# A change to a kernel

A Trainium2 kernel in Tile. Each change is traced through the code before it is run; then its result is given, and at the end why.

## The inputs

From the reference program:

~~~python
D_MODEL = 1024
BATCH = 1
SEQ = 256
DEPTH = 2
HEAD_DIM = 64
N_HEADS = D_MODEL // HEAD_DIM
N_SB_HEADS = N_HEADS // 2
N_MOBA_HEADS = N_HEADS - N_SB_HEADS
N_FOX_HEADS = N_HEADS
Q_BLOCK = 128
MOBA_BLOCK = 256
MOBA_TOPK = 3
ROPE_THETA = 10000.0
MEM_LEN = 256
XA_HEADS = 4
XA_HEAD_DIM = 64
XA_DIM = XA_HEADS * XA_HEAD_DIM
D_FF = 2816
CONV_WIDTH = 3
RMS_EPS = 1e-6
NEG_INF = -1e9
N_EVEN = (DEPTH + 1) // 2
N_ODD = DEPTH // 2
kernel_name = "hybrid_stickbreak_moba_fox_convffn"
_drawn_inputs = setup_inputs
def setup_inputs(seed: int = 0) -> dict:
    key = jax.random.key(seed)
    ks = jax.random.split(key, 24)
    nrm = lambda k, shape, s: jax.random.normal(k, shape, jnp.float32) * s
    D = D_MODEL
    positions = jnp.broadcast_to(jnp.arange(SEQ, dtype=jnp.int32)[None, :], (BATCH, SEQ))
    fox_b_f = (jnp.broadcast_to(jnp.linspace(1.0, 4.0, N_FOX_HEADS, dtype=jnp.float32), (N_ODD, N_FOX_HEADS))
               + nrm(ks[9], (N_ODD, N_FOX_HEADS), 0.1))
    return {
        "x": nrm(ks[0], (BATCH, SEQ, D), 1.0),
        "mem": nrm(ks[1], (BATCH, MEM_LEN, D), 1.0),
        "positions": positions,
        "norm_mix_g": 1.0 + nrm(ks[2], (DEPTH, D), 0.02),
        "norm_xa_g": 1.0 + nrm(ks[3], (DEPTH, D), 0.02),
        "norm_mem_g": 1.0 + nrm(ks[4], (DEPTH, D), 0.02),
        "norm_ffn_g": 1.0 + nrm(ks[5], (DEPTH, D), 0.02),
        "ab_w_in": nrm(ks[6], (N_EVEN, D, 3 * D), D ** -0.5),
        "ab_w_out": nrm(ks[7], (N_EVEN, D, D), D ** -0.5),
        "fox_w_in": nrm(ks[8], (N_ODD, D, 3 * D + N_FOX_HEADS), D ** -0.5),
        "fox_b_f": fox_b_f,
        "fox_w_out": nrm(ks[10], (N_ODD, D, D), D ** -0.5),
        "xa_w_q": nrm(ks[11], (DEPTH, D, XA_DIM), D ** -0.5),
        "xa_w_kv": nrm(ks[12], (DEPTH, D, 2 * XA_DIM), D ** -0.5),
        "xa_w_out": nrm(ks[13], (DEPTH, XA_DIM, D), XA_DIM ** -0.5),
        "ffn_w_up": nrm(ks[14], (DEPTH, D, 2 * D_FF), D ** -0.5),
        "ffn_conv_w": nrm(ks[15], (DEPTH, CONV_WIDTH, 2 * D_FF), CONV_WIDTH ** -0.5),
        "ffn_conv_b": nrm(ks[16], (DEPTH, 2 * D_FF), 0.02),
        "ffn_w_down": nrm(ks[17], (DEPTH, D_FF, D), D_FF ** -0.5),
        "final_norm_g": 1.0 + nrm(ks[18], (D,), 0.02),
    }
def setup_inputs(seed=0):
    import zlib
    import numpy as np
    out = dict(_drawn_inputs(seed))
    spreads = {}
    factors = {'norm_mix_g': 3.379,
     'norm_xa_g': 8.0,
     'norm_mem_g': 8.0,
     'norm_ffn_g': 2.732,
     'ffn_conv_b': 2.902,
     'final_norm_g': 2.9}
    for name, (base, spread) in spreads.items():
        noise = np.random.default_rng([zlib.crc32(name.encode()), seed]).standard_normal(out[name].shape)
        drawn = base * np.exp(spread * noise) if base else spread * noise
        out[name] = __import__('jax').numpy.asarray(drawn.astype(out[name].dtype))
    for name, factor in factors.items():
        out[name] = (out[name] * factor).astype(out[name].dtype)
    return out
~~~

## The kernel

This version passes the check below.

~~~python
from contextlib import ExitStack
import numpy as np
import concourse.bass as bass
import concourse.tile as tile
from concourse import mybir
from concourse._compat import with_exitstack
F32 = mybir.dt.float32
F32R = mybir.dt.float32r
BF16 = mybir.dt.bfloat16
I32 = mybir.dt.int32
AF = mybir.ActivationFunctionType
ALU = mybir.AluOpType
AX = mybir.AxisListType
P = 128
T = 256
D = 1024
KD = D // P
DH = 64
DFF = 2816
KF = DFF // P
BLK = 1024
EPS = 1e-6
SCALE = DH ** -0.5
MASKED = -1e30
G_MIX, G_XA, G_MEM, G_FFN, G_FIN = 0, 16, 32, 48, 64
C_CONV = 72
C_BF = C_CONV + 2 * 4 * 2 * KF
C_FREQ = C_BF + 1
N_SMALL = C_FREQ + 1
K_ID, K_TRI, K_NONE, K_ONE, K_ROT, K_MASK = 0, 128, 256, 384, 512, 640
N_CONST = 640 + 384
DOWN = ((0, 8), (8, 15), (15, 22))
TWO_PI = 6.283185307179586
MAGIC = 12582912.0
def _pieces():
    rest, out = TWO_PI, []
    for bits in (8, 8, 8, 24):
        e = int(np.floor(np.log2(rest)))
        q = 2.0 ** (e - bits + 1)
        c = float(np.floor(rest / q) * q)
        out.append(c)
        rest -= c
    return out
class Block:
    def __init__(self, hi, lo):
        self.hi = hi
        self.lo = lo
@with_exitstack
def trunk(ctx: ExitStack, tc: tile.TileContext, a: dict, out: bass.AP):
    nc = tc.nc
    pool = lambda name, bufs=1, **kw: ctx.enter_context(tc.tile_pool(name=name, bufs=bufs, **kw))
    cst = pool("cst")
    wraw = pool("wraw", 7)
    wsp = pool("wsp", 5)
    act = pool("act", 1)
    tmp = pool("tmp", 2)
    psA = pool("psA", 3, space=bass.MemoryType.PSUM)
    psS = pool("psS", 2, space=bass.MemoryType.PSUM)
    psT = pool("psT", 2, space=bass.MemoryType.PSUM)
    psM = pool("psM", 1, space=bass.MemoryType.PSUM)
    def bank(pl, tag, width=512):
        return pl.tile([P, 512], F32, tag=tag, name=tag)[:, :width]
    def block(src, cols=BLK):
        raw = wraw.tile([P, BLK], F32, tag="raw", name="raw")
        hi = wsp.tile([P, BLK], F32R, tag="whi", name="whi")
        lo = wsp.tile([P, BLK], F32R, tag="wlo", name="wlo")
        s = slice(0, cols)
        nc.sync.dma_start(raw[:, s], src)
        nc.scalar.activation(hi[:, s], raw[:, s], AF.Copy)
        nc.vector.tensor_sub(lo[:, s], raw[:, s], hi[:, s].bitcast(F32))
        return Block(hi, lo)
    xT = [act.tile([P, T], F32, tag=f"h{k}", name=f"h{k}") for k in range(KD)]
    for k in range(KD):
        nc.sync.dma_start(xT[k], a["x"][:, k * T:(k + 1) * T])
    small = cst.tile([P, N_SMALL], F32, name="small")
    nc.sync.dma_start(small, a["small"])
    const = cst.tile([P, N_CONST], F32, name="const")
    ident = const[:, K_ID:K_ID + P]
    tri = const[:, K_TRI:K_TRI + P]
    negones = const[:, K_NONE:K_NONE + P]
    ones = const[:, K_ONE:K_ONE + P]
    rot = const[:, K_ROT:K_ROT + P]
    cmask = const[:, K_MASK:K_MASK + 384]
    half = cst.tile([P, 2], F32, name="half")
    nc.gpsimd.memset(half, -0.5)
    def col(c):
        return small[:, c:c + 1]
    def split_ps(ps, hi, lo):
        nc.scalar.activation(hi, ps, AF.Copy)
        nc.vector.tensor_sub(lo, ps, hi.bitcast(F32))
    def split_scaled(src, g, hi, lo):
        nc.scalar.activation(hi, src, AF.Copy, scale=g)
        nc.vector.scalar_tensor_tensor(lo, src, g, hi.bitcast(F32), op0=ALU.mult, op1=ALU.subtract)
    class Stats:
        def __init__(self):
            self.acc = None
            self.n = 0
        def add(self, h):
            sq = tmp.tile([P, T], F32, tag="sq", name="sq", bufs=3)
            nc.scalar.activation(sq, h, AF.Square)
            self.n += 1
            if self.n == KD:
                self.last = sq
            elif self.acc is None:
                self.acc = sq
            else:
                nc.gpsimd.tensor_tensor(sq, sq, self.acc, op=ALU.add)
                self.acc = sq
        def finish(self, row=True, keep=""):
            ps = bank(psM, "misc")
            for t in range(2):
                s = slice(t * P, (t + 1) * P)
                nc.tensor.matmul(ps[:, 2 * t:2 * t + 1], self.acc[:, s], ones[:, 0:1], start=True, stop=False)
                nc.tensor.matmul(ps[:, 2 * t:2 * t + 1], self.last[:, s], ones[:, 0:1], start=False, stop=True)
            ms = tmp.tile([P, 2], F32, tag="ms", name="ms")
            nc.vector.tensor_scalar(ms, ps[:, 0:4:2], 1.0 / D, EPS, op0=ALU.mult, op1=ALU.add)
            r = act.tile([P, 2], F32, tag="rcol" + keep, name="rcol", bufs=1 if keep else 2)
            nc.gpsimd.tensor_tensor(r, ms, half, op=ALU.pow)
            dg = tmp.tile([P, T], F32, tag="diag", name="diag", bufs=1)
            for t in range(2):
                nc.vector.tensor_scalar(dg[:, t * P:(t + 1) * P], ident, r[:, t:t + 1], None, op0=ALU.mult)
            pb = bank(psM, "misc")
            nc.tensor.matmul(pb[:, :T], ones, dg, start=True, stop=True)
            rb = act.tile([P, T], F32, tag="rrow" + keep, name="rrow", bufs=1 if keep else 2)
            nc.scalar.copy(rb, pb[:, :T])
            return r, rb
    def normed(h, g0, tag, stats=None):
        hs, ls = [], []
        for k in range(KD):
            hi = act.tile([P, T], F32R, tag=tag + "h", name=tag + "h", bufs=NB[tag])
            lo = act.tile([P, T], F32R, tag=tag + "l", name=tag + "l", bufs=NB[tag])
            split_scaled(h[k], col(g0 + k), hi, lo)
            hs.append(hi)
            ls.append(lo)
        return hs, ls
    NB = {"x": 8, "g": 22}
    def proj(b, off, xs, k0=0, ps=None, first=True, last=True, m=P):
        xh, xl = xs
        ps = bank(psA, "acc", T) if ps is None else ps
        n = len(xh)
        for k in range(n):
            s = slice(off + k * m, off + k * m + m)
            nc.tensor.matmul(ps[:m], b.hi[:, s], xh[k], start=first and k == 0, stop=False)
            nc.tensor.matmul(ps[:m], b.hi[:, s], xl[k], start=False, stop=False)
            nc.tensor.matmul(ps[:m], b.lo[:, s], xh[k], start=False, stop=last and k == n - 1)
        return ps
    def proj_nat(bs, xs, t):
        xh, xl = xs
        ps = bank(psA, "acc", T)
        s = slice(t * P, (t + 1) * P)
        for k in range(KD):
            b = bs[k // 4]
            w = slice((k % 4) * T, (k % 4 + 1) * T)
            nc.tensor.matmul(ps, xh[k][:, s], b.hi[:, w], start=k == 0, stop=False)
            nc.tensor.matmul(ps, xh[k][:, s], b.lo[:, w], start=False, stop=False)
            nc.tensor.matmul(ps, xl[k][:, s], b.hi[:, w], start=False, stop=k == KD - 1)
        return ps
    def head_out(po, hb, v, vc, pt):
        nc.tensor.matmul(po[hb:hb + DH, 0:T], v[0][:, vc:vc + DH], pt[:, 0:T], start=True, stop=False)
        nc.tensor.matmul(po[hb:hb + DH, P:T], v[1][:, vc:vc + DH], pt[:, T:T + P], start=False, stop=True)
    def pair_split(po):
        oh = act.tile([P, T], F32R, tag="gh", name="oh", bufs=NB["g"])
        ol = act.tile([P, T], F32R, tag="gl", name="ol", bufs=NB["g"])
        split_ps(po, oh, ol)
        return oh, ol
    def stick_scores(q, k, hb):
        h = slice(hb, hb + DH)
        z = bank(psS, "sc", 384)
        nc.tensor.matmul(z[:, 0:T], k[h, 0:P], q[h, 0:T], start=True, stop=True)
        nc.tensor.matmul(z[:, T:384], k[h, P:T], q[h, P:T], start=False, stop=True, skip_group_check=True)
        e = tmp.tile([P, 384], F32, tag="s1", name="s1")
        nc.scalar.activation(e, z, AF.Abs)
        nc.scalar.activation(e, e, AF.Exp, scale=-1.0)
        nc.scalar.activation(e, e, AF.Ln, bias=1.0)
        sp = tmp.tile([P, 384], F32, tag="s2", name="s2")
        nc.vector.scalar_tensor_tensor(sp, z, 0.0, e, op0=ALU.max, op1=ALU.add)
        for c in (0, T):
            nc.gpsimd.affine_select(sp[:, c:c + P], sp[:, c:c + P], [[1, P]], ALU.is_gt, 0.0,
                                    base=0, channel_multiplier=-1)
        acc = dict(start=False, stop=True, skip_group_check=True)
        nc.tensor.matmul(z[:, 0:T], tri, sp[:, 0:T], **acc)
        nc.tensor.matmul(z[:, T:384], tri, sp[:, T:384], **acc)
        nc.tensor.matmul(z[:, P:T], negones, sp[:, T:384], **acc)
        pt = tmp.tile([P, 384], F32, tag="pt", name="pt", bufs=3)
        nc.scalar.activation(pt, z, AF.Exp)
        for c in (0, T):
            nc.gpsimd.affine_select(pt[:, c:c + P], pt[:, c:c + P], [[1, P]], ALU.is_gt, 0.0,
                                    base=0, channel_multiplier=-1)
        return pt
    def soft_scores(q, k, hb, decay=None):
        h = slice(hb, hb + DH)
        s = bank(psS, "sc", 384)
        for c, qs, n in ((P, slice(P, T), T), (0, slice(0, P), P)):
            d = s[:, c:c + n]
            nc.tensor.matmul(d, q[h, qs], k[h, 0:n], start=c > 0, stop=decay is None, skip_group_check=True)
            if decay is not None:
                nc.tensor.matmul(d, decay[0][:, qs], decay[1][:, 0:n], start=False, stop=True, skip_group_check=True)
        p = tmp.tile([P, 384], F32, tag="s1", name="s1")
        mx = tmp.tile([P, 2], F32, tag="mx", name="mx")
        sm = tmp.tile([P, 2], F32, tag="sm", name="sm")
        cut = (slice(0, P), slice(P, 384))
        for i, c in enumerate(cut):
            nc.vector.tensor_tensor_reduce(p[:, c], s[:, c], cmask[:, c], 1.0, -3.0e38, op0=ALU.add, op1=ALU.max,
                                           accum_out=mx[:, i:i + 1])
        nc.vector.tensor_scalar(mx, mx, -1.0, None, op0=ALU.mult)
        for i, c in enumerate(cut):
            nc.scalar.activation(p[:, c], p[:, c], AF.Exp, bias=mx[:, i:i + 1], accum_out=sm[:, i:i + 1])
        nc.vector.reciprocal(sm, sm)
        for i, c in enumerate(cut):
            nc.vector.tensor_scalar(p[:, c], p[:, c], sm[:, i:i + 1], None, op0=ALU.mult)
        ps = bank(psT, "tr", 384)
        for c in (0, P, T):
            nc.tensor.transpose(ps[:, c:c + P], p[:, c:c + P], ident)
        pt = tmp.tile([P, 384], F32, tag="pt", name="pt", bufs=3)
        nc.scalar.copy(pt, ps)
        return pt
    def rope_tables():
        pi = act.tile([P, T], I32, tag="gh", name="ropei", bufs=NB["g"])
        nc.sync.dma_start(pi, a["positions"].partition_broadcast(P))
        f = lambda n: act.tile([P, T], F32, tag="gh", name=n, bufs=NB["g"])
        ang, kk, kh, kp = f("ra"), f("rk"), f("rh"), f("rp")
        eng = nc.gpsimd
        eng.tensor_copy(ang, pi)
        eng.tensor_scalar(ang, ang, col(C_FREQ), None, op0=ALU.mult)
        c = _pieces()
        def reduce(parts):
            eng.tensor_scalar(kk, ang, 1.0 / TWO_PI, MAGIC, op0=ALU.mult, op1=ALU.add)
            eng.tensor_scalar(kk, kk, -MAGIC, None, op0=ALU.add)
            if parts:
                eng.tensor_scalar(kh, kk, MAGIC * 2048.0, -MAGIC * 2048.0, op0=ALU.add, op1=ALU.add)
                eng.tensor_tensor(kk, kk, kh, op=ALU.subtract)
            for i, ci in enumerate(c):
                for n in (kh, kk) if parts else (kk,):
                    eng.tensor_scalar(kp, n, ci, None, op0=ALU.mult)
                    eng.tensor_tensor(ang, ang, kp, op=ALU.subtract)
        reduce(True)
        reduce(False)
        pi_f = float(np.nextafter(np.float32(np.pi), np.float32(0)))
        eng.tensor_scalar(ang, ang, pi_f, -pi_f, op0=ALU.min, op1=ALU.max)
        sin = cst.tile([P, T], F32, name="sin")
        cos = cst.tile([P, T], F32, name="cos")
        nc.scalar.activation(sin, ang, AF.Sin)
        nc.scalar.activation(cos, ang, AF.Sin, scale=0.5)
        eng.tensor_tensor(cos, cos, cos, op=ALU.mult)
        eng.tensor_scalar(cos, cos, -2.0, 1.0, op0=ALU.mult, op1=ALU.add)
        return sin, cos
    def rope(x, sin, cos):
        ps = bank(psM, "misc", T)
        nc.tensor.matmul(ps, rot, x, start=True, stop=True)
        t = tmp.tile([P, T], F32, tag="rt", name="rt")
        nc.vector.tensor_mul(t, ps, sin)
        nc.gpsimd.tensor_tensor(x, x, cos, op=ALU.mult)
        nc.vector.tensor_add(x, x, t)
    def decay_rows(xs, rb):
        b = block(a["fox_f"], 8 * 16)
        ps = proj(b, 0, xs, m=16)
        f = lambda n: act.tile([P, T], F32, tag="gh", name=n, bufs=NB["g"])[:16]
        fb = lambda n: act.tile([P, 2 * T], BF16, tag="gl", name=n, bufs=NB["g"])[:16, :T]
        x, e, u, w = f("fx"), f("fe"), f("fu"), f("fw")
        nc.vector.tensor_mul(x, ps[:16], rb[:16])
        nc.vector.tensor_scalar(x, x, small[:16, C_BF:C_BF + 1], None, op0=ALU.add)
        nc.scalar.activation(e, x, AF.Abs)
        nc.scalar.activation(e, e, AF.Exp, scale=-1.0)
        nc.vector.tensor_scalar(u, e, 1.0, None, op0=ALU.add)
        nc.scalar.activation(w, u, AF.Ln)
        nc.vector.scalar_tensor_tensor(u, u, -1.0, e, op0=ALU.add, op1=ALU.subtract)
        nc.vector.tensor_sub(w, w, u)
        nc.vector.scalar_tensor_tensor(x, x, 0.0, w, op0=ALU.min, op1=ALU.subtract)
        one = f("fone")
        nc.vector.memset(one, 1.0)
        c = f("fc")
        nc.vector.tensor_tensor_scan(c, one, x, 0.0, op0=ALU.mult, op1=ALU.add)
        parts = []
        for i in range(3):
            p = fb(f"fp{i}")
            nc.vector.tensor_copy(p, c)
            if i < 2:
                nc.vector.tensor_sub(c, c, p)
            n = fb(f"fn{i}")
            nc.vector.tensor_scalar(n, p, -1.0, None, op0=ALU.mult)
            parts.append((p, n))
        ct = tmp.tile([P, 4, T], BF16, tag="ct", name="ct", bufs=1)
        cs = tmp.tile([P, 4, T], BF16, tag="cs", name="cs", bufs=1)
        nc.gpsimd.memset(ct, 1.0)
        nc.gpsimd.memset(cs, 1.0)
        for i, (p, n) in enumerate(parts):
            for g in range(4):
                nc.sync.dma_start(ct[32 * g + i:32 * g + i + 1], p[4 * g:4 * g + 4])
                nc.sync.dma_start(cs[32 * g + 3 + i:32 * g + 4 + i], n[4 * g:4 * g + 4])
        return lambda h: (ct[32 * (h // 4):32 * (h // 4) + 6, h % 4], cs[32 * (h // 4):32 * (h // 4) + 6, h % 4])
    def residual(h, j, ps, stats):
        nc.vector.tensor_add(h[j], ps, h[j])
        stats.add(h[j])
    def qkv_pair(w, xs, rb):
        res = []
        for i, nm in enumerate(("q", "k")):
            ps = proj(block(w[i]), 0, xs)
            x = tmp.tile([P, T], F32, tag=nm, name=nm, bufs=3)
            if nm == "q":
                nc.vector.scalar_tensor_tensor(x, ps, SCALE, rb, op0=ALU.mult, op1=ALU.mult)
            else:
                nc.vector.tensor_mul(x, ps, rb)
            res.append(x)
        return res
    def values(w, xs, rc, tag, bufs):
        v = []
        b = [block(w[0]), block(w[1])]
        for t in range(2):
            ps = proj_nat(b, xs, t)
            x = tmp.tile([P, T], F32, tag=tag, name=tag, bufs=bufs)
            nc.scalar.activation(x, ps, AF.Copy, scale=rc[:, t:t + 1])
            v.append(x)
        return v
    def mixer(h, stats, g0, w, w_out, layer, filler):
        xs = normed(h, g0, "x")
        r, rb = stats.finish()
        oh, ol = [], []
        if layer == 0:
            sincos = rope_tables()
        else:
            decay = decay_rows(xs, rb)
        for g in range(4):
            qk = [qkv_pair(w[6 * g:6 * g + 2], xs, rb)]
            v = values(w[6 * g + 2:6 * g + 4], xs, r, "v", 4)
            qk.append(qkv_pair(w[6 * g + 4:6 * g + 6], xs, rb))
            for pr in range(2):
                q, k = qk[pr]
                if layer == 0 and g >= 2:
                    rope(q, *sincos)
                    rope(k, *sincos)
                po = bank(psA, "acc", T)
                for hh in range(2):
                    if layer == 0 and g < 2:
                        pt = stick_scores(q, k, hh * DH)
                    elif layer == 0:
                        pt = soft_scores(q, k, hh * DH)
                    else:
                        pt = soft_scores(q, k, hh * DH, decay(4 * g + 2 * pr + hh))
                    head_out(po, hh * DH, v, (2 * pr + hh) * DH, pt)
                a_, b_ = pair_split(po)
                oh.append(a_)
                ol.append(b_)
        res = filler()
        st = Stats()
        for j in range(KD):
            residual(h, j, proj(block(w_out[j]), 0, (oh, ol)), st)
        return st, res
    def mem_keys(layer):
        xs = normed(memT, G_MEM + 8 * layer, "g")
        ks = []
        for i in range(2):
            ps = proj(block(a["xa_k"][layer, i]), 0, xs)
            x = tmp.tile([P, T], F32, tag="mk", name="mk", bufs=2)
            nc.vector.tensor_mul(x, ps, rbm)
            ks.append(x)
        return xs, ks
    def cross(h, stats, layer, memory):
        xs = normed(h, G_XA + 8 * layer, "x")
        r, rb = stats.finish()
        ms, ks = memory
        qs = []
        for i in range(2):
            ps = proj(block(a["xa_q"][layer, i]), 0, xs)
            x = tmp.tile([P, T], F32, tag="mq", name="mq", bufs=2)
            nc.vector.scalar_tensor_tensor(x, ps, SCALE, rb, op0=ALU.mult, op1=ALU.mult)
            qs.append(x)
        probs = []
        vals = None
        for hh in range(4):
            q, k, hb = qs[hh // 2], ks[hh // 2], (hh % 2) * DH
            hs = slice(hb, hb + DH)
            s = bank(psS, "sc")
            for t in range(2):
                nc.tensor.matmul(s[:, t * T:(t + 1) * T], q[hs, t * P:(t + 1) * P], k[hs], start=t == 0, stop=True,
                                 skip_group_check=True)
            mx = tmp.tile([P, 2], F32, tag="mx", name="mx")
            sm = tmp.tile([P, 2], F32, tag="sm", name="sm")
            nc.vector.tensor_reduce(mx, s.rearrange("p (t m) -> p t m", t=2), AX.X, ALU.max, negate=True)
            p = tmp.tile([P, 512], F32, tag="wide", name="xp", bufs=6)
            for t in range(2):
                c = slice(t * T, (t + 1) * T)
                nc.scalar.activation(p[:, c], s[:, c], AF.Exp, bias=mx[:, t:t + 1], accum_out=sm[:, t:t + 1])
            nc.vector.reciprocal(sm, sm)
            for t in range(2):
                c = slice(t * T, (t + 1) * T)
                nc.vector.tensor_scalar(p[:, c], p[:, c], sm[:, t:t + 1], None, op0=ALU.mult)
            ps = bank(psT, "tr")
            for t in range(2):
                for m in range(2):
                    nc.tensor.transpose(ps[:, m * T + t * P:m * T + (t + 1) * P],
                                        p[:, t * T + m * P:t * T + (m + 1) * P], ident)
            pt = tmp.tile([P, 512], F32, tag="wide", name="xpt", bufs=6)
            nc.scalar.copy(pt, ps)
            probs.append(pt)
        vals = values(a["xa_v"][layer], ms, rm, "mv", 2)
        oh, ol = [], []
        for pr in range(2):
            po = bank(psA, "acc", T)
            for hh in range(2):
                hb = hh * DH
                vc = (2 * pr + hh) * DH
                for m in range(2):
                    nc.tensor.matmul(po[hb:hb + DH], vals[m][:, vc:vc + DH],
                                     probs[2 * pr + hh][:, m * T:(m + 1) * T], start=m == 0, stop=m == 1)
            a_, b_ = pair_split(po)
            oh.append(a_)
            ol.append(b_)
        st = Stats()
        for j in range(KD):
            if j % 4 == 0:
                b = block(a["xa_o"][layer, j // 4])
            residual(h, j, proj(b, (j % 4) * 2 * P, (oh, ol)), st)
        return st
    def ffn(h, stats, layer):
        xs = normed(h, G_FFN + 8 * layer, "x")
        r, rb = stats.finish(row=True)
        gh, gl = [], []
        base = C_CONV + layer * 4 * 2 * KF
        for f in range(KF):
            u = tmp.tile([P, 2 * T], F32, tag="wide", name="u", bufs=6)
            c = tmp.tile([P, 2 * T], F32, tag="wide", name="c", bufs=6)
            for i in range(2):
                j = base + (i * KF + f) * 4
                o = i * T
                ps = proj(block(a["up"][layer, 2 * f + i]), 0, xs)
                nc.vector.tensor_mul(u[:, o:o + T], ps, rb)
                nc.scalar.activation(c[:, o:o + T], u[:, o:o + T], AF.Identity, scale=col(j + 2), bias=col(j + 3))
                for d in (1, 2):
                    nc.vector.scalar_tensor_tensor(c[:, o + d:o + T], u[:, o:o + T - d], col(j + 2 - d),
                                                   c[:, o + d:o + T], op0=ALU.mult, op1=ALU.add)
            gate, val = c[:, 0:T], c[:, T:2 * T]
            nc.scalar.activation(gate, gate, AF.Silu)
            nc.vector.tensor_mul(gate, gate, val)
            hi = act.tile([P, T], F32R, tag="gh", name="gh", bufs=NB["g"])
            lo = act.tile([P, T], F32R, tag="gl", name="gl", bufs=NB["g"])
            split_ps(gate, hi, lo)
            gh.append(hi)
            gl.append(lo)
        st = Stats()
        for j in range(KD):
            ps = None
            for i, (k0, k1) in enumerate(DOWN):
                b = block(a["down"][layer, j, :, k0 * P:k1 * P], (k1 - k0) * P)
                ps = proj(b, 0, (gh[k0:k1], gl[k0:k1]), ps=ps, first=i == 0, last=k1 == KF)
            residual(h, j, ps, st)
        return st
    st = Stats()
    for k in range(KD):
        st.add(xT[k])
    nc.sync.dma_start(const, a["const"])
    memT = []
    for k in range(KD):
        memT.append(cst.tile([P, T], F32, name=f"mem{k}"))
    def load_memory():
        ms = Stats()
        for k in range(KD):
            nc.sync.dma_start(memT[k], a["mem"][:, k * T:(k + 1) * T])
            ms.add(memT[k])
        return ms.finish(keep="m")
    h = xT
    rm = rbm = None
    for layer in range(2):
        def filler():
            nonlocal rm, rbm
            if layer == 0:
                rm, rbm = load_memory()
            return mem_keys(layer)
        w_in, w_out = (a["ab_in"], a["ab_out"]) if layer == 0 else (a["fox_in"], a["fox_out"])
        st, memory = mixer(h, st, G_MIX + 8 * layer, w_in, w_out, layer, filler)
        st = cross(h, st, layer, memory)
        st = ffn(h, st, layer)
    r, rb = st.finish()
    for k in range(KD):
        o = tmp.tile([P, 2 * T], F32, tag="wide", name="out", bufs=6)[:, :T]
        nc.vector.scalar_tensor_tensor(o, h[k], col(G_FIN + k), rb, op0=ALU.mult, op1=ALU.mult)
        nc.sync.dma_start(out[k * P:(k + 1) * P, :], o)
def _layout(inp):
    c = np.ascontiguousarray
    def kt(w):
        return w.reshape(w.shape[0] // P, P, w.shape[1]).transpose(1, 0, 2)
    def tiles(w, js):
        k = kt(w)
        return np.concatenate([k[:, :, j * P:(j + 1) * P].reshape(P, -1) for j in js], axis=1)
    def qkv(w):
        k = kt(w)
        out = []
        for g in range(4):
            out += [tiles(w, [j]) for j in (2 * g, KD + 2 * g)]
            out += [k[:, i:i + 4, 2 * D + g * T:2 * D + (g + 1) * T].reshape(P, -1) for i in (0, 4)]
            out += [tiles(w, [j]) for j in (2 * g + 1, KD + 2 * g + 1)]
        return c(np.stack(out))
    d = {}
    d["x"] = c(kt(inp["x"][0].T).reshape(P, -1))
    d["mem"] = c(kt(inp["mem"][0].T).reshape(P, -1))
    d["positions"] = c(inp["positions"][0])
    d["ab_in"] = qkv(inp["ab_w_in"][0])
    fox = inp["fox_w_in"][0]
    d["fox_in"] = qkv(fox[:, :3 * D])
    d["fox_f"] = c(kt(fox[:, 3 * D:]).reshape(P, -1))
    for n, w in (("ab_out", inp["ab_w_out"][0]), ("fox_out", inp["fox_w_out"][0])):
        d[n] = c(np.stack([tiles(w, [j]) for j in range(KD)]))
    st = lambda f, ws: c(np.stack([np.stack(f(w)) for w in ws]))
    d["xa_q"] = st(lambda w: [tiles(w, [j]) for j in range(2)], inp["xa_w_q"])
    d["xa_k"] = st(lambda w: [tiles(w, [j]) for j in range(2)], inp["xa_w_kv"])
    d["xa_v"] = st(lambda w: [kt(w[:, T:])[:, i:i + 4].reshape(P, -1) for i in (0, 4)], inp["xa_w_kv"])
    d["xa_o"] = st(lambda w: [tiles(w, range(i, i + 4)) for i in (0, 4)], inp["xa_w_out"])
    d["up"] = st(lambda w: [tiles(w, [i * KF + f]) for f in range(KF) for i in range(2)], inp["ffn_w_up"])
    d["down"] = st(lambda w: [tiles(w, [j]) for j in range(KD)], inp["ffn_w_down"])
    small = np.zeros((P, N_SMALL), np.float32)
    vec = lambda v: v.reshape(-1, P).T
    for base, n in ((G_MIX, "norm_mix_g"), (G_XA, "norm_xa_g"), (G_MEM, "norm_mem_g"), (G_FFN, "norm_ffn_g")):
        for l in range(2):
            small[:, base + 8 * l:base + 8 * l + 8] = vec(inp[n][l])
    small[:, G_FIN:G_FIN + 8] = vec(inp["final_norm_g"])
    for l in range(2):
        for i in range(4):
            v = inp["ffn_conv_w"][l, i] if i < 3 else inp["ffn_conv_b"][l]
            small[:, C_CONV + l * 8 * KF + i:C_CONV + (l + 1) * 8 * KF:4] = vec(v)
    small[:16, C_BF] = inp["fox_b_f"][0]
    freq = (10000.0 ** (-np.arange(DH // 2) / (DH // 2))).astype(np.float32)
    small[:, C_FREQ] = np.tile(freq, 4)
    d["small"] = small
    const = np.zeros((P, N_CONST), np.float32)
    i = np.arange(P)
    const[:, K_ID:K_ID + P] = np.eye(P)
    const[:, K_TRI:K_TRI + P] = np.where(i[:, None] >= i[None, :], -1.0, 0.0)
    const[:, K_NONE:K_NONE + P] = -1.0
    const[:, K_ONE:K_ONE + P] = 1.0
    for m in range(P):
        if m % DH < DH // 2:
            const[m + DH // 2, K_ROT + m] = -1.0
        else:
            const[m - DH // 2, K_ROT + m] = 1.0
    diag = np.where(i[:, None] >= i[None, :], 0.0, MASKED)
    const[:, K_MASK:K_MASK + P] = diag
    const[:, K_MASK + T:K_MASK + 384] = diag
    d["const"] = const
    return d
def kernel(**inputs):
    import concourse.bacc as bacc
    from concourse.bass_utils import run_bass_kernel_spmd
    inp = {k: np.asarray(v) for k, v in inputs.items()}
    arrays = _layout(inp)
    nc = bacc.Bacc("TRN2", target_bir_lowering=False, num_devices=1)
    aps = {n: nc.dram_tensor(n, v.shape, mybir.dt.from_np(v.dtype), kind="ExternalInput").ap()
           for n, v in arrays.items()}
    out = nc.dram_tensor("out", (D, T), F32, kind="ExternalOutput").ap()
    with tile.TileContext(nc) as tc:
        trunk(tc, aps, out)
    r = run_bass_kernel_spmd(nc, [arrays], core_ids=[0])
    return np.ascontiguousarray(r.results[0]["out"].T).reshape(1, T, D)
~~~

## The check

Each version is built for the chip and then run in the instruction-level simulator with its race detector on. The run must end, and the outputs must be finite and agree with the reference within bounds. A version can fail by a data race, a semaphore race, a deadlock, NaN or inf, wrong values, a read of memory that it has not written, or a refusal by the build. The simulator fills memory that was never written with NaN and refuses most reads of bytes that still belong to an earlier tile. Tile gives a tile its slot at its first write; tiles of one tag take their slots in the order in which the code first writes them, while other ready work may be reordered; a deadlock over slots is found when the kernel is built. The race detector takes semaphore waits and drains, with what follows from them, as order. Queue order serves between TensorE's matmuls and transposes, except in the row-tile case below; on another engine it does not order a compute instruction's write after an earlier compute instruction's read, whatever the distance. It also counts as data races, when nothing orders them, two engines on one PSUM bank and 32-partition quadrant, reads included; two matmuls from different row tiles of one tiling mode into one bank and quadrant; and two Pool instructions in which different Q7 cores both read or both write the same 16 partitions, the cores being counted from each operand's start partition. A wait on an engine's compute instruction covers its earlier compute instructions. Most reads of SBUF or PSUM bytes last written under another tensor's name are refused, padding included.

## Change 1, to the kernel above

~~~diff
--- before.py
+++ after.py
@@ -70,10 +70,10 @@
         nc.vector.tensor_sub(lo[:, s], raw[:, s], hi[:, s].bitcast(F32))
         return Block(hi, lo)
     xT = [act.tile([P, T], F32, tag=f"h{k}", name=f"h{k}") for k in range(KD)]
+    small = cst.tile([P, N_SMALL], F32, name="small")
+    nc.scalar.dma_start(small[:, :C_CONV], a["small"][:, :C_CONV])
     for k in range(KD):
         nc.sync.dma_start(xT[k], a["x"][:, k * T:(k + 1) * T])
-    small = cst.tile([P, N_SMALL], F32, name="small")
-    nc.sync.dma_start(small, a["small"])
     const = cst.tile([P, N_CONST], F32, name="const")
     ident = const[:, K_ID:K_ID + P]
     tri = const[:, K_TRI:K_TRI + P]
@@ -95,7 +95,7 @@
         def __init__(self):
             self.acc = None
             self.n = 0
-        def add(self, h):
+        def add(self, h, eng=nc.gpsimd):
             sq = tmp.tile([P, T], F32, tag="sq", name="sq", bufs=3)
             nc.scalar.activation(sq, h, AF.Square)
             self.n += 1
@@ -104,7 +104,7 @@
             elif self.acc is None:
                 self.acc = sq
             else:
-                nc.gpsimd.tensor_tensor(sq, sq, self.acc, op=ALU.add)
+                eng.tensor_tensor(sq, sq, self.acc, op=ALU.add)
                 self.acc = sq
         def finish(self, row=True, keep=""):
             ps = bank(psM, "misc")
@@ -315,12 +315,17 @@
         xs = normed(h, g0, "x")
         r, rb = stats.finish()
         oh, ol = [], []
-        if layer == 0:
-            sincos = rope_tables()
-        else:
+        if layer == 1:
             decay = decay_rows(xs, rb)
         for g in range(4):
+            if layer == 0 and g == 1:
+                sincos = rope_tables()
+                nc.scalar.preload_act_table_set("natural_log_exp_and_others")
             qk = [qkv_pair(w[6 * g:6 * g + 2], xs, rb)]
+            if layer == 0 and g == 0:
+                nc.sync.dma_start(const, a["const"])
+                nc.sync.dma_start(small[:, C_CONV:], a["small"][:, C_CONV:])
+                nc.scalar.preload_act_table_set("natural_log_exp_and_others")
             v = values(w[6 * g + 2:6 * g + 4], xs, r, "v", 4)
             qk.append(qkv_pair(w[6 * g + 4:6 * g + 6], xs, rb))
             for pr in range(2):
@@ -446,8 +451,7 @@
         return st
     st = Stats()
     for k in range(KD):
-        st.add(xT[k])
-    nc.sync.dma_start(const, a["const"])
+        st.add(xT[k], nc.vector)
     memT = []
     for k in range(KD):
         memT.append(cst.tile([P, T], F32, name=f"mem{k}"))
~~~

### Trace

1. The diff, hunk by hunk.
- Hunk 1: `small` (pool `cst`, [128, 426] fp32, since `C_CONV` = 72, `C_BF` = 72 + 176 = 248 + 176 = 424, `N_SMALL` = 426) is declared earlier. Columns 0:72 are loaded by a DMA on the ACT queue, ahead of the `xT` loads. The whole-tile load on SP is removed.
- Hunks 2 and 3: `Stats.add` takes an engine argument, default `nc.gpsimd`, for the add into `sq` (tag `sq`, bufs 3).
- Hunk 4: in `mixer`, `rope_tables()` moves to the start of g == 1 of layer 0. The `const` load and the load of `small[:, 72:426]` are placed after the first `qkv_pair` of g == 0 in layer 0. Two `preload_act_table_set` calls are added on ACT.
- Hunk 5: the first statistics use `nc.vector`, and the `const` DMA before the layer loop is removed.

2. The first part of `small`. The constant is checked first: 2 * 4 * 2 * 22 = 352, and 72 + 352 = 424, which agrees with step 1. Columns 0:72 hold G_MIX, G_XA, G_MEM, G_FFN and G_FIN (64..71). The first reader is `normed(h, g0, "x")` with `col(0 + k)`, k = 0..7, all below 72. The ACT DMA is fp32 to fp32 with no cast, so it is a plain hardware-descriptor copy, which ACT may issue. It is traced before `normed`, so Tile records the read-after-write. These reads are covered.

3. The second part of `small`. Its readers are `col(C_FREQ)` = 425 in `rope_tables`, `small[:16, 424:425]` in `decay_rows` (layer 1), and `col(j + ...)` from 72 upward in `ffn`. Is any of them traced before the load at g == 0? `rope_tables` now runs at g == 1, after the load. `decay_rows` and `ffn` come later still. No reader precedes `nc.sync.dma_start(small[:, C_CONV:], ...)`.

4. `sincos`. It is used under `layer == 0 and g >= 2` and assigned at g == 1, so the name is bound in time. The `gh` tag has 22 slots. At g == 1 two `oh` tiles are live, and `rope_tables` adds `ropei`, `ra`, `rk`, `rh`, `rp`, for 7 in all. At the end of the mixer, 8 `oh` and 8 `normed(memT, ..., "g")` tiles make 16, and the rope tiles can be released once `sin` and `cos` are written. The count stays within 22, so no slot cycle arises here.

5. The VectorE add. `eng.tensor_tensor(sq, sq, self.acc, op=ALU.add)` has two SBUF inputs of [128, 256] fp32, both starting at partition 0, which is legal on VectorE. Trips: k = 0 sets `acc`; k = 1..6 add in place, and each frees the previous `acc`; k = 7 sets `last`. At most `acc`, the current `sq` and one more are live against 3 slots, and the engine swap does not alter that count.

6. The `const` tile: who writes it, and when. After the change the only writer is `nc.sync.dma_start(const, a["const"])` inside `mixer`, under `layer == 0 and g == 0`. The trace order in layer 0 is:
- `xs = normed(h, g0, "x")`
- `r, rb = stats.finish()`
- `qk = [qkv_pair(w[0:2], xs, rb)]`
- then the `const` DMA.

Does anything in the first three read `const`? `finish` does, three times:
- `nc.tensor.matmul(ps[:, 2 * t:2 * t + 1], self.acc[:, s], ones[:, 0:1], start=True, stop=False)`, where `ones` is `const[:, 384:512]`, so column 384 is read for t = 0 and t = 1, twice each.
- `nc.vector.tensor_scalar(dg[:, t * P:(t + 1) * P], ident, r[:, t:t + 1], None, op0=ALU.mult)`, where `ident` is `const[:, 0:128]`.
- `nc.tensor.matmul(pb[:, :T], ones, dg, start=True, stop=True)`, which reads `const[:, 384:512]`.

In the earlier version the DMA stood right after the `st.add` loop, before `mixer` was called. The removed line was the only write ahead of these reads, and the read-after-write wait that the first matmul had on it goes with it. No memset or other instruction writes `const`; the `memset` near it targets `half`.

7. Can the scheduler rescue the order? Dependencies follow the order in which accesses are traced. The matmuls in `finish` are traced when `const` has no writer, so they wait on nothing for it. The later DMA writes bytes that earlier instructions read, which makes it a write-after-read: it is placed behind those readers, not ahead of them. So on every schedule that runs, the first matmul of `finish` reads column 384 of `const` on 128 partitions before a byte of it has been loaded. Pool `cst` has had no earlier tile on those bytes, so they are memory never written.

8. What the read turns into. The check lists a read of unwritten memory as a failure of its own. If the simulator let the read pass with its NaN fill, the path would be `ps` → `ms` → `r` → `dg` → `rb` → `q`, `k`, `v`, and every output would be NaN. That is a consequence that comes after the read. One further point is open: Tile gives a tile its slot at its first write, and here `const` is read before that write while the write is held behind the reads. The builder could report this as a refusal or a cycle. The lines that decide it are not printed, and the Trainium skill does not say.

9. The preload calls. The set name matches one in the Trainium skill, "ScalarE: Activation LUTs", which says this set holds both exp and ln and that the compiler puts a load before every activation that needs one. The ACT neighbours of the first call are the `hi` copies of `block`. Those of the second are `Sin` in `rope_tables` before it and copies after it. Copy is present in every set according to the same page. That page also warns that a function missing from the active set gives wrong values with no fault, which would matter if `Sin` were moved behind the second preload without a reload. The body of `preload_act_table_set` is not printed. Any such effect arises at g == 1, well after step 6.

10. Weighing. Steps 2 to 5 close on trace order and slot counts. Step 9 leaves only a late and uncertain effect. Steps 6 and 7 give a fault that holds on every schedule and is met at the first matmul of the kernel: `ones[:, 0:1]` is read from `const` before its only DMA. NaN in the outputs would follow from it, and a build-time complaint about the unwritten tile is possible but rests on unseen behaviour. The forecast is a failure by a read of memory that was never written.

Verdict before the run: it reads memory that it has not written, or goes out of bounds (chance of passing: 2 in 100).

### Result

The version read memory that it had not written, or went out of bounds.

~~~text
RuntimeError: Attempt to read data for sbuf tensor const_100 (id: 15) accessed memory that's uninitialized
~~~

## Trying a fix

Step 6 found this fault: `const_100` in the message is the tile `const`, which `finish` reads through `ones` and `ident` before its moved DMA. Columns 0:512 must be written before the first `finish`; `rot` and `cmask`, first read at g == 2, can stay late.

~~~diff
--- before.py
+++ after.py
@@ -324,5 +324,5 @@
             qk = [qkv_pair(w[6 * g:6 * g + 2], xs, rb)]
             if layer == 0 and g == 0:
-                nc.sync.dma_start(const, a["const"])
+                nc.sync.dma_start(const[:, K_ROT:], a["const"][:, K_ROT:])
                 nc.sync.dma_start(small[:, C_CONV:], a["small"][:, C_CONV:])
                 nc.scalar.preload_act_table_set("natural_log_exp_and_others")
@@ -453,4 +453,5 @@
     for k in range(KD):
         st.add(xT[k], nc.vector)
+    nc.sync.dma_start(const[:, :K_ROT], a["const"][:, :K_ROT])
     memT = []
     for k in range(KD):
~~~

The first DMA now writes `ident`, `tri`, `negones` and `ones` before any reader in the code, and the second writes columns 512:1024 before `rope` and `soft_scores` at g == 2. The two parts are disjoint, cover all 1024 columns and need no new tile. The first fault may have hidden another: the preload calls, above all the one traced after `Sin`, have not yet been exercised by a full run. That risk is moderate, so a pass is likely. Chance of passing: 88 in 100.

The patched version passed the check.

The pass confirms that `ones` and `ident` are now loaded before `finish`, and that both preloads and the late loads satisfy the check; a chip was not run, and no run tested those hunks alone. The patch cures the fault but gives up the delay for columns 0:512. "Columns 0:512 must be written before the first `finish`" is too wide: `finish` reads 0:128 and 384:512, so `tri` and `negones` could load late.

## Why change 1 failed

A read traced before any write to its bytes has no write to wait on. The rule comes from the order in which the code issues its accesses: in layer 0, `mixer` calls `stats.finish()` before the loop over `g`. The whole-tile DMA after the `st.add` loop protected these lines before the change. A chip would be harmed too (not run): `r` and `rb` would be formed from leftover SBUF bytes and scale `q`, `k` and `v`.

The trace in hindsight. Step 6 decided it, and step 7 showed that no schedule reorders the reads and the load. Three details were wrong without affecting the verdict. Step 1 writes 72 + 176 = 248 + 176 = 424 as one equation, where the sum is 72 + 176 + 176 = 424. Step 6 says that `finish` reads `const` three times and leaves out the line with `self.last[:, s]`, a fourth reading line, though its "twice each" allows for it. Step 8 routes `v` through `rb`, but `values` scales it by `r`.

The result settles the doubt of step 8, which rested on unprinted builder lines: the build accepted the read before the first write, and the simulator refused the read itself before NaN spread. Step 9 rested on the unprinted body of `preload_act_table_set`. The patched version keeps both preload calls and passes, so they cause no failure in the check; the chip's behaviour is not run.

To carry over. When a change delays the load of a tile, list every view of that tile and find each view's first reader in trace order, including readers inside helpers such as `finish`. The write of the bytes that each reader touches must stand before that reader in the code.
